# A change to a kernel

A Trainium2 kernel in raw Bass. Each change is traced through the code before it is run; then its result is given, and at the end why.

## The inputs

From the reference program:

~~~python
D_MODEL = 1024
BATCH = 1
SEQ = 512
DEPTH = 2
WIDTH_A = D_MODEL // 2
HEAD_DIM_A = 64
N_HEADS_A = WIDTH_A // HEAD_DIM_A
DILATED_BRANCHES = ((128, 1), (512, 4), (2048, 16))
ROPE_THETA = 10000.0
WIDTH_R = D_MODEL // 4
N_HEADS_R = 4
V_DIM_R = WIDTH_R // N_HEADS_R
QK_DIM_R = V_DIM_R // 2
RET_CHUNK = 128
WIDTH_G = D_MODEL // 4
N_HEADS_G = 4
V_DIM_G = WIDTH_G // N_HEADS_G
QK_DIM_G = V_DIM_G // 2
GLA_LOW_RANK = 16
GLA_TAU = 16.0
GLA_CHUNK = 64
MIX_WIDTH = WIDTH_A + WIDTH_R + WIDTH_G
PROJ_SIZES = (WIDTH_A, WIDTH_A, WIDTH_A,
              N_HEADS_R * QK_DIM_R, N_HEADS_R * QK_DIM_R, WIDTH_R, WIDTH_R,
              N_HEADS_G * QK_DIM_G, N_HEADS_G * QK_DIM_G, WIDTH_G, WIDTH_G, GLA_LOW_RANK)
PROJ_WIDTH = sum(PROJ_SIZES)
D_FF = 128 * ((8 * D_MODEL // 3 + 127) // 128)
CONV_WIDTH = 3
DEEPNORM_ALPHA = (2 * DEPTH) ** 0.25
DEEPNORM_BETA = (8 * DEPTH) ** -0.25
LN_EPS = 1e-5
HEAD_NORM_EPS = 1e-6
A_WIDTH = 512
A_CONV = 3
B_WIDTH = 512
def setup_inputs(seed=0):
    out = dict(first_inputs(seed))
    for name, value in second_inputs(seed + 1).items():
        if name != "x":
            out[name + "_2"] = value
    return out
def setup_inputs(seed=0):
    import zlib
    import numpy as np
    out = dict(_drawn_inputs(seed))
    spreads = {}
    factors = {'b_alpha': 5.006,
     'mix_scale': 3.635,
     'conv_b': 4.278,
     'ab_conv_b_bias_2': 5.798,
     'ab_ln_g_2': 2.968,
     'ab_ln_b_2': 7.905,
     'diff_lam_2': 2.88,
     'diff_norm_g_2': 3.28,
     'moe_br_g_2': 37.185,
     'moe_br_e_2': 21.751}
    for name, (base, spread) in spreads.items():
        noise = np.random.default_rng([zlib.crc32(name.encode()), seed]).standard_normal(out[name].shape)
        drawn = base * np.exp(spread * noise) if base else spread * noise
        out[name] = jnp.asarray(drawn.astype(out[name].dtype))
    for name, factor in factors.items():
        out[name] = (out[name] * factor).astype(out[name].dtype)
    return out
~~~

## The kernel

This version passes the check below. Parts that the changes do not touch are left out, as marked.

~~~python
from contextlib import ExitStack
import numpy as np
import concourse.bass as bass
from concourse import mybir
F32 = mybir.dt.float32
I32 = mybir.dt.int32
F32R = mybir.dt.float32r
ALU = mybir.AluOpType
ACT = mybir.ActivationFunctionType
AX_X = mybir.AxisListType.X
P = 128
SEQ = 512
D = 1024
DEPTH = 2
TT = SEQ // P
KD = D // P
BANK = 512
HEADS_A, HD_A = 8, 64
VHEAD = HD_A + 1
BIG = 3.0e38
HEADS_R, QK_R = 4, 32
# ... lines 22 to 33 left out
NEG = -1.0e30
# ... lines 35 to 37 left out
    half = dim // 2
# ... lines 39 to 46 left out
    parts = {}
# ... lines 48 to 59 left out
    kk = np.arange(P)[:, None]
# ... lines 61 to 74 left out
    def sem(self, name):
        s = self.nc.alloc_semaphore(f"{self.name}_{name}")
        self.sems.append(s)
        return s
    def sb(self, name, shape, dt=F32):
        return self.stack.enter_context(self.nc.sbuf_tensor(f"{self.name}_{name}", shape, dt))
# ... lines 81 to 89 left out
class Chain:
    def __init__(self, eng, sem):
        self.eng, self.sem, self.n = eng, sem, 0
    def link(self, ins):
        self.n += 1
        ins.then_inc(self.sem, 1)
        self.eng.wait_ge(self.sem, self.n)
def rounded(a):
    return a.bitcast(F32R)
def split_product(nc, out, st, mv, start, stop):
    nc.tensor.matmul(out, rounded(st[0]), rounded(mv[0]), start=start, stop=False)
    nc.tensor.matmul(out, rounded(st[0]), rounded(mv[1]), start=False, stop=False)
    return nc.tensor.matmul(out, rounded(st[1]), rounded(mv[0]), start=False, stop=stop)
class Weights:
    RING = 2
    SLOT = 2048
    def __init__(self, nc, G, name, loads):
        self.nc, self.G, self.loads = nc, G, loads
        sem = lambda n: nc.alloc_semaphore(f"{name}_{n}")
        self.loaded = [sem(f"w_loaded{r}") for r in range(self.RING)]
        self.high = sem("w_high")
        self.split = sem("w_split")
# ... lines 112 to 152 left out
        raw, high, low = [self.G[w][:, r, 0:n] for w in ("w_raw", "w_high", "w_low")]
# ... lines 154 to 159 left out
    def parts(self, s, col, n):
        return [self.G[w][:, s % self.RING, col:col + n] for w in ("w_high", "w_low")]
def k_slots(w, col, width, step=None, parts=2):
    n = KD // parts
    return [[(0, n, step or width, w(h * n * P, (h + 1) * n * P, col, col + width))] for h in range(parts)]
class Split:
    def __init__(self, nc, ph, G, turned, bank):
        self.nc, self.G, self.turned, self.bank = nc, G, turned, bank
        self.high, self.low = ph.sem("high_done"), ph.sem("low_done")
    def places(self, t, j):
        at = lambda a: a[:, 4 * j:4 * j + 4, t * P:(t + 1) * P]
# ... lines 171 to 189 left out
        ones_set = ph.sem("ones_set")
# ... lines 191 to 196 left out
        X, ps, ident = G["X"], G["ps"], G["ident"]
        split = Split(nc, ph, G, transposed, lambda t, j: ps[2 * t + j])
# ... lines 199 to 240 left out
    for c, (col, width, kind) in enumerate(PROJ_CHUNKS):
# ... lines 242 to 249 left out
        c, m, _, col = jobs[i]
# ... lines 251 to 254 left out
        c, m, kind, col = jobs[i]
# ... lines 256 to 267 left out
        evacuated = ph.sem("evacuated")
# ... lines 269 to 272 left out
        ps, XH, XL = G["ps"], G["XH"], G["XL"]
# ... lines 274 to 371 left out
    order = lambda hp: range(TT) if hp % 2 == 0 else reversed(range(TT))
    units = [(hp, t) for hp in range(HEADS_A // 2) for t in order(hp)]
# ... lines 374 to 380 left out
        ones_set = ph.sem("ones_set")
# ... lines 382 to 391 left out
        ps, ident = G["ps"], G["ident"]
# ... lines 393 to 461 left out
            def copy(i):
                n = units[i][1] + 1
                dve.wait_ge(turned, 2 * i + 2)
                if i >= 2:
                    dve.wait_ge(mixed, i - 1)
                nc.vector.tensor_copy(PT[:, 2 * (i % 2) + 1, 0:n, :], turn_bank(1)[:, 0:n * P].rearrange("p (k n) -> p k n", n=P)
                                      ).then_inc(copied_by_dve, 1)
# ... lines 469 to 489 left out
            def copy(i):
                n = units[i][1] + 1
                act.wait_ge(turned, 2 * i + 1)
                if i >= 2:
                    act.wait_ge(mixed, i - 1)
                nc.scalar.copy(PT[:, 2 * (i % 2), 0:n, :], turn_bank(0)[:, 0:n * P].rearrange("p (k n) -> p k n", n=P)
                               ).then_inc(copied_by_act, 1)
# ... lines 497 to 516 left out
        self.squares = ph.sb("head_squares", [P, c1 - c0])
# ... lines 518 to 523 left out
        V, y = self.nc.vector, self.by_head(self.Y[:, t, self.cols])
# ... lines 525 to 541 left out
    units = [(k, h) for k in range(TT) for h in range(HEADS_R)]
# ... lines 543 to 557 left out
        dve_step = ph.sem("dve_step")
# ... lines 559 to 565 left out
        ps, c = G["ps"], G["c"]
# ... lines 567 to 645 left out
        _, kd, grow, kt = gla_tables(G)
# ... lines 647 to 655 left out
        dve_step = ph.sem("dve_step")
# ... lines 657 to 665 left out
        ps, c = G["ps"], G["c"]
# ... lines 667 to 680 left out
                last = nc.tensor.transpose(ps[4][:, t * P:(t + 1) * P], kd[:, t * P:(t + 1) * P], G["ident"])
# ... lines 682 to 751 left out
        dve_step = ph.sem("dve_step")
# ... lines 753 to 756 left out
        ps, ident = G["ps"], G["ident"]
        heads = lambda a: a.rearrange("p (h e) -> p h e", h=HN)
        spread = lambda a: a.rearrange("p (h o) -> p h o", o=1).to_broadcast([P, HN, 64])
        split = Split(nc, ph, G, turned, lambda t, j: ps[2 * t + j])
# ... lines 761 to 834 left out
def output_norm_phase(nc, name, l, G, H, weights, g_dram, b_dram, next_weights=None):
    slots = len(weights.loads)
    with Phase(nc, name) as ph:
# ... lines 838 to 847 left out
        dve_step = ph.sem("dve_step")
# ... lines 849 to 854 left out
        ps, X, XL, XH, ident = G["ps"], G["X"], G["XL"], G["XH"], G["ident"]
        split = Split(nc, ph, G, turned, lambda t, j: ps[2 * t + j])
# ... lines 857 to 941 left out
def ffn_up_phase(nc, l, G, H, weights, next_weights):
# ... lines 943 to 949 left out
    with Phase(nc, "ffn_up") as ph:
# ... lines 951 to 957 left out
        mod_loaded = [ph.sem(f"mod_loaded{r}") for r in range(2)]
# ... lines 959 to 977 left out
        ps, XH, XL, ident = G["ps"], G["XH"], G["XL"], G["ident"]
# ... lines 979 to 1089 left out
    found, at = {}, 0
# ... lines 1091 to 1095 left out
    sb = lambda n, shape: ctx.enter_context(nc.sbuf_tensor(f"{name}_{n}", shape, F32))
    for n in ("XH", "XL"):
        G[n] = sb(n, [P, KD, SEQ])
    for n in ("w_raw", "w_high", "w_low"):
        G[n] = sb(n, [P, Weights.RING, Weights.SLOT])
# ... lines 1101 to 1133 left out
HEADS_C, HD_C = 8, 64
IDX_HEADS, IDX_DIM = 8, 32
TOPK = min(256, SEQ // 4)
HEADS_D, HD_D = 4, 64
# ... lines 1138 to 1149 left out
DROPPED = -3.0e38
# ... lines 1151 to 1167 left out
    parts = {}
# ... lines 1169 to 1182 left out
def norm_mod_phase(nc, name, G, g_dram, shift, scale, following=None, room=None, layer=None):
    with Phase(nc, name) as ph:
        gain = ph.sb("gain", [P, D])
        both = ph.sb("gain_scaled", [P, D])
        sq = ph.sb("squares", [P, D])
# ... lines 1188 to 1201 left out
        mod_loaded = [ph.sem(f"mod_loaded{r}") for r in range(3)]
        ps, X = G["ps"], G["X"]
        split = Split(nc, ph, G, turned, lambda t, j: ps[2 * t + j])
# ... lines 1205 to 1258 left out
                        last = nc.tensor.transpose(ps[2 * t + j][:, n * P:(n + 1) * P], h[:, t, k * P:(k + 1) * P], G["ident"])
# ... lines 1260 to 1270 left out
def conv_mix_phase(nc, G, weights, gate, router):
# ... lines 1272 to 1281 left out
    with Phase(nc, "conv_mix") as ph:
# ... lines 1283 to 1296 left out
        sq = ph.sb("squares", [P, 4, SEQ])
# ... lines 1298 to 1330 left out
        ps, X, XH, XL, ident = G["ps"], G["X"], G["XH"], G["XL"], G["ident"]
# ... lines 1332 to 1357 left out
        def _(pe):
# ... lines 1359 to 1396 left out
            def tile(s, t):
                toks = slice(t * P, (t + 1) * P)
                high, low = (ya_high_part, ya_low_part) if s < 2 else (XH, XL)
# ... lines 1400 to 1430 left out
        def _(act):
# ... lines 1432 to 1439 left out
            def make_diag(m):
                if m > 1:
                    act.wait_ge(diag_used, m - 1)
                for n in range(PE_TAPS):
                    col = 4 * (own_taps(m) + n) + m
# ... lines 1445 to 1587 left out
        for name, c0, c1 in (("g", 0, GROUPS), ("e", GROUPS, self.COLS)):
# ... lines 1589 to 1591 left out
class NormRoute:
    def __init__(self, nc, ph, G, router, gain, both, squares, rows, features):
        self.nc, self.G, self.router = nc, G, router
        self.gain, self.both, self.sq, self.rows, self.features = gain, both, squares, rows, features
# ... lines 1596 to 1620 left out
        self.nc.vector.scalar_tensor_tensor(self.both, self.G["mod"][:, 4 * D:5 * D], 1.0, self.gain, ALU.add, ALU.mult).then_inc(self.gain_done, 1)
# ... lines 1622 to 1628 left out
    def finish(self, dve, t):
# ... lines 1630 to 1637 left out
        self.nc.vector.tensor_tensor(self.rows(t), self.rows(t), self.G["mod"][:, 3 * D:4 * D], ALU.add).then_inc(self.shifted, 1)
# ... lines 1639 to 1643 left out
                last = self.nc.tensor.transpose(self.G["ps"][2 * t + j][:, n * P:(n + 1) * P], self.rows(t)[:, k * P:(k + 1) * P], self.G["ident"])
            last.then_inc(self.turned, 1)
    def copy(self, act, t):
        for j in range(2):
            act.wait_ge(self.turned, 2 * t + j + 1)
            self.nc.scalar.copy(self.features(j)[:, :, t * P:(t + 1) * P],
                                self.G["ps"][2 * t + j][:, :].rearrange("p (k n) -> p k n", k=4)).then_inc(self.copied, 1)
# ... lines 1651 to 1655 left out
            last = self.nc.tensor.matmul(self.G["ps"][LOGIT_BANK][:, t * Router.COLS:(t + 1) * Router.COLS],
                                         self.features(k // 4)[:, k % 4, t * P:(t + 1) * P], self.w[:, k, :],
                                         start=(k == 0), stop=(k == KD - 1))
        last.then_inc(self.routed, 1)
class RouterChain:
    def __init__(self, nc, ph, G, router, spare, late, early):
        self.nc, self.G, self.router = nc, G, router
        pairs = TOP_E * TT
        room = [late] + list(early)
# ... lines 1665 to 1680 left out
        self.half, self.pairs = kept(1), kept(1)
# ... lines 1682 to 1688 left out
        self.fine, self.eq, self.val, self.both, self.base = [passing(TT, EXPERTS) for _ in range(5)]
# ... lines 1690 to 1702 left out
        self.chosen = ph.sem("chosen")
# ... lines 1704 to 1712 left out
    def on_tensor(self, pe):
# ... lines 1714 to 1716 left out
        pe.wait_ge(self.chosen, 1)
        nc.tensor.matmul(self.RANK[:, 0:E], c2["before"], self.both[:, 0, :], start=True, stop=True, skip_group_check=True)
        nc.tensor.matmul(self.RANK[:, E:(TT + 1) * E], c2["ones"], flat(self.both[:, :, :]), start=True, stop=False, skip_group_check=True)
        nc.tensor.matmul(self.RANK[:, E:TT * E], c2["before"], flat(self.both[:, 1:TT, :]), start=False, stop=False, skip_group_check=True)
        for s in range(2, TT + 1):
            last = nc.tensor.matmul(self.RANK[:, s * E:(TT + 1) * E], c2["ones"], flat(self.both[:, 0:TT + 1 - s, :]), start=False, stop=s == TT,
                                    skip_group_check=True)
# ... lines 1724 to 1731 left out
        nc.tensor.matmul(self.COUNT[:, 0:BLOCKS], c2["ones"], self.valid[:, :], start=True, stop=True).then_inc(self.counted, 1)
# ... lines 1733 to 1738 left out
    def on_vector(self, dve):
        nc, G, c2 = self.nc, self.G, self.G["c2"]
        V = nc.vector
        self.chain = Chain(dve, self.step)
        link = self.chain.link
# ... lines 1744 to 1747 left out
        order = c2["index_e_less"]
        link(V.tensor_tensor(all3(self.L), G["ps"][LOGIT_BANK][:, 0:TT * Router.COLS].rearrange("p (t n) -> p t n", t=TT),
                             rows(self.router.b[:, :], Router.COLS), ALU.add))
# ... lines 1751 to 1770 left out
        V.tensor_tensor(all3(self.both), self.oh[:, 0, :, :], self.oh[:, 1, :, :], ALU.add).then_inc(self.chosen, 1)
# ... lines 1772 to 1781 left out
        link(V.tensor_tensor_scan(self.block_end[:, :], c2["ones"][:, 0:E], self.n_blocks[:, :], 0.0, ALU.mult, ALU.add))
# ... lines 1783 to 1806 left out
        V.tensor_scalar(self.valid[:, :], listed, 0.5, None, ALU.is_gt).then_inc(self.marked, 1)
# ... lines 1808 to 1818 left out
        V, G, link = self.nc.vector, self.G, self.chain.link
# ... lines 1820 to 1830 left out
        self.last, self.end = last, end
        self.parity = odd % 2
    def at(self, times, plus=0):
# ... lines 1834 to 1844 left out
    at = slice(block, block + 1) if isinstance(block, int) else bass.ds(block, 1)
# ... lines 1846 to 1866 left out
PLACES = UP_SLOTS + DOWN_SLOTS
KU = KD // 2
KDN = D_EXP // P // DOWN_SLOTS
class ExpertWeights:
    def __init__(self, nc, ctx, i, G):
# ... lines 1872 to 1875 left out
        self.raw = ctx.enter_context(nc.sbuf_tensor(f"expert{i}_w_raw", [P, self.own, slot], F32))
# ... lines 1877 to 1895 left out
def expert_phase(nc, i, G, weights, router):
    UP, DOWN, PARTS = UP_SLOTS, DOWN_SLOTS, PART_PLACES
    with Phase(nc, f"expert{i}") as ph:
# ... lines 1899 to 1901 left out
        low = ph.sb("w_low", [P, PARTS, Weights.SLOT])
# ... lines 1903 to 1925 left out
        ps, ident, d = G["ps"], G["ident"], G["d"]
# ... lines 1927 to 1931 left out
        def slot(e, n):
            if e.j is None and e.odd == 0 and n < UP:
                return n, n, 1
            number = e.at(PLACES, n - DOWN)
# ... lines 1936 to 2017 left out
        def _(pe):
            def turn_rows(e, half, first):
                n = 0 if first else e.at(2, 2)
                par = 0 if first else (e.parity + 1) % 2
                if half == 0:
                    pe.wait_ge(rows_loaded[par], 16 if first else e.halved(16, 3))
# ... lines 2024 to 2035 left out
            def up_slot(e, r):
# ... lines 2037 to 2042 left out
                for k in range(KU):
                    kk = half * KU + k
# ... lines 2045 to 2049 left out
            def down_slot(e, n, r):
# ... lines 2051 to 2056 left out
                for c in range(2):
                    for k in range(KDN):
                        kk = r * KDN + k
# ... lines 2060 to 2105 left out
        def _(act):
            def weight(e, n):
                number, place, loads = slot(e, n)
                act.wait_ge(loaded[place], loads * 16)
                if not (e.j is None and e.odd == 0 and n < PARTS):
                    act.wait_ge(used, number - PARTS + 1)
                nc.scalar.copy(rounded(high[:, part_of(e, n), :]), weights.place(place)).then_inc(w_high, 1)
# ... lines 2113 to 2118 left out
            def hidden_parts(e):
                act.wait_ge(hidden_turned, e.at(1))
                nc.scalar.copy(rounded(hh[:, :, :]), ps[HIDDEN_BANK][:, :].rearrange("p (k n) -> p k n", k=D_EXP // P)).then_inc(hidden_high, 1)
# ... lines 2122 to 2126 left out
            def down_rows(e):
# ... lines 2128 to 2131 left out
                nc.scalar.copy(y[:, par, 0:BANK], down_bank(0)[:, :]).then_inc(y_by_act, 1)
# ... lines 2133 to 2140 left out
        def _(dve):
            def weight(e, n):
                number, place, _ = slot(e, n)
                dve.wait_ge(w_high, number + 1)
# ... lines 2145 to 2162 left out
            def down_rows(e):
# ... lines 2164 to 2167 left out
                nc.vector.tensor_copy(y[:, par, BANK:D], down_bank(1)[:, :]).then_inc(y_by_dve, 1)
# ... lines 2169 to 2176 left out
class Combine:
# ... lines 2178 to 2209 left out
    def gate_pool(self, pool, t):
        u = self.rows[1][:, t, :]
        pool.wait_ge(self.summed, t + 1)
        self.nc.gpsimd.tensor_tensor(u, u, self.gate_row, ALU.mult).then_inc(self.gated_by_pool, 1)
    def add(self, dve, t):
# ... lines 2215 to 2218 left out
        X = self.G["X"][:, t, :]
        self.nc.vector.tensor_tensor(X, X, self.rows[1][:, t, :], ALU.add).then_inc(self.added, 1)
    def square(self, act, t):
# ... lines 2222 to 2224 left out
        self.nc.scalar.activation(self.squares, self.G["X"][:, t, :], ACT.Square, accum_out=self.ss[:, t:t + 1]).then_inc(self.squared, 1)
# ... lines 2226 to 2236 left out
def bias_norm_phase(nc, G, g_dram, shift, scale, following, layer):
# ... lines 2238 to 2247 left out
    with Phase(nc, "bias_norm") as ph:
# ... lines 2249 to 2270 left out
        dve_step = ph.sem("dve_step")
# ... lines 2272 to 2279 left out
        mod_loaded = [ph.sem(f"mod_loaded{r}") for r in range(3)]
# ... lines 2281 to 2299 left out
        def _(sp):
# ... lines 2301 to 2305 left out
            for r, (c0, c1) in enumerate(((D, 2 * D), (0, D), (2 * D, MOD))):
                sp.dma_start(G["mod"][:, c0:c1], row_of(G["mod_dram"][layer:layer + 1, c0:c1], c1 - c0)).then_inc(mod_loaded[r], 16)
# ... lines 2308 to 2313 left out
            sp.wait_ge(mod_loaded[2], 16)
# ... lines 2315 to 2317 left out
        def _(dve):
            V = nc.vector
            link = Chain(dve, dve_step).link
            def scale_rows(t):
# ... lines 2322 to 2326 left out
                if t % 2 == 1:
                    dve.wait_ge(scaled, t + 1)
                    dve.wait_ge(mod_loaded[1], 16)
# ... lines 2330 to 2345 left out
            V.tensor_tensor(rounded(part[:, :, 1, :]), wide[:, :, :], part[:, :, 0, :], ALU.subtract).then_inc(parts_done, 1)
            hits = 0
            for p in range(PAIRS):
                for half in range(1 if by_sign[p] else 2):
# ... lines 2350 to 2352 left out
                    V.tensor_scalar(rounded(hit[:, hits % RING_DVE, :]), pos[:, :], reach[:, j:j + 1], None, ALU.is_le).then_inc(hit_done, 1)
                    hits += 1
                if p == 1:
                    dve.wait_ge(gain_loaded, 16)
                    dve.wait_ge(mod_loaded[0], 16)
# ... lines 2358 to 2365 left out
        def _(pool):
            pool.wait_ge(mod_loaded[1], 16)
# ... lines 2368 to 2371 left out
        def _(pe):
            def turn_rows(t):
                pe.wait_ge(by_dve if t % 2 else by_pool, t // 2 + 1)
                for j in range(2):
                    if t >= 2:
                        pe.wait_ge(split.low, 2 * (t - 2) + j + 1)
# ... lines 2378 to 2440 left out
COL_QC, COL_KC, COL_VC, COL_QI = 0, 512, 1024, 1536
COL_KI = COL_QI + IDX_HEADS * IDX_DIM
COL_WI = COL_KI + IDX_DIM
COL_QD = COL_WI + IDX_HEADS
COL_KD, COL_VD = COL_QD + 512, COL_QD + 1024
# ... lines 2446 to 2473 stand in the diff
    shift, scale = mod(0), mod(1)
    with Phase(nc, "attn_project") as ph:
        ph.sems += weights.sems
        gain, squares = [S["VD"][:, j:j + 2, :].rearrange("p m n -> p (m n)") for j in (0, 2)]
# ... lines 2478 to 2480 left out
        mod_loaded = [ph.sem(f"mod_loaded{r}") for r in range(3)]
        scaled = ph.sem("scaled")
# ... lines 2483 to 2489 stand in the diff
        qi = ph.sb("q_index", [P, 2, SEQ])
        ki = ph.sb("k_index", [P, SEQ])
        wi = ph.sb("w_index", [P, TT, IDX_HEADS])
# ... lines 2493 to 2497 left out
        score = ph.sb("score", [P, 2, SEQ])
        top8 = ph.sb("top8", [P, 8])
        pos_loaded = ph.sem("pos_loaded")
        product_done = ph.sem("product_done")
        evacuated = ph.sem("evacuated")
# ... lines 2503 to 2505 left out
        dve_step = ph.sem("dve_step")
        ps, XH, XL, d = G["ps"], G["XH"], G["XL"], G["d"]
        last_user = lambda s: ((product_done, number(s // SLOTS, len(chunks[s // SLOTS]) - 1) + 1) if s % SLOTS == SLOTS - 1
# ... lines 2509 to 2511 left out
        def _(sp):
# ... lines 2513 to 2520 stand in the diff
            weights.load(sp, 2 * Weights.RING)
            sp.wait_ge(combine.added, TT)
            mod_part(2 * D, MOD).then_inc(mod_loaded[2], 16)
            weights.load(sp)
            sp.wait_ge(mod_loaded[2], 16)
        @block.tensor
        def _(pe):
# ... lines 2528 to 2534 stand in the diff
                                 start=True, stop=True, tile_position=(r, 0)).then_inc(index_done, 1)
            def turn_rows(t):
# ... lines 2537 to 2540 left out
                for j in range(2):
                    if t >= 2:
                        pe.wait_ge(split.low, 2 * (t - 2) + j + 1)
# ... lines 2544 to 2547 left out
            def values(t, half):
                pe.wait_ge(weights.split, half + 1)
                pe.wait_ge(split.low, 2 * t + half + 1)
# ... lines 2551 to 2559 left out
            for t in range(TT):
                values(t, 0)
                if t + 1 < TT:
                    turn_rows(t + 1)
                values(t, 1)
            for s in range(SLOTS, N_SLOTS):
                c, half = s // SLOTS, s % SLOTS
                pe.wait_ge(weights.split, s + 1)
# ... lines 2568 to 2599 stand in the diff
            def rectify(u):
                t, h = units[u]
# ... lines 2602 to 2616 left out
            split.high_part(act, 2)
            combine.square(act, 3)
# ... lines 2619 to 2632 stand in the diff
                        if name == "VC":
# ... lines 2634 to 2640 stand in the diff
        @block.gpsimd
        def _(pool):
            def shift_rows(t):
                pool.wait_ge(scaled, t + 1)
# ... lines 2645 to 2655 stand in the diff
        def _(dve):
            V = nc.vector
            link = Chain(dve, dve_step).link
            def scale_rows(t):
                combine.scale(dve, t, rows[:, t, :], both[:, :]).then_inc(scaled, 1)
                if t == 0:
                    dve.wait_ge(scaled, 1)
                    dve.wait_ge(mod_loaded[1], 16)
                    V.tensor_tensor(rows[:, t, :], rows[:, t, :], shift, ALU.add).then_inc(by_dve, 1)
            dve.wait_ge(gain_loaded, 16)
            dve.wait_ge(mod_loaded[0], 16)
# ... lines 2667 to 2686 left out
            dve.wait_ge(pos_loaded, 32)
            link(V.tensor_copy(pos[:, :], pos_i[:, :]))
# ... lines 2689 to 2710 stand in the diff
        SL = ph.sb("scores", [P, 2, 2, SEQ])
        PR = ph.sb("probs", [P, 2, 2, SEQ])
        PT = ph.sb("probs_t", [P, 4, TT, P])
        neg_max = ph.sb("neg_max", [P, 2 * N])
        inv_sum = ph.sb("inv_sum", [P, N, 2])
        bias_loaded = [ph.sem(f"bias_loaded{r}") for r in range(3)]
        consts_set = ph.sem("consts_set")
        scores_done = ph.sem("scores_done")
        max_done = ph.sem("max_done")
        exp_done = ph.sem("exp_done")
        turned = ph.sem("turned")
        copied_by_act = ph.sem("turned_copied_by_act")
        copied_by_dve = ph.sem("turned_copied_by_dve")
# ... lines 2724 to 2729 stand in the diff
        turn_bank = lambda m: ps[4 + m]
# ... lines 2731 to 2733 left out
        def _(sp):
            for i, (hp, t) in enumerate(units):
                if i >= 3:
                    sp.wait_ge(max_done, 2 * (i - 3) + 2)
                for m in range(2):
                    sp.dma_start(bias[:, i % 3, m, :], G["bias_dram"][(2 * hp + m) * TT + t, :, :]).then_inc(bias_loaded[i % 3], 16)
        @block.gpsimd
        def _(pool):
            nc.gpsimd.tensor_copy(rounded(S["ident"][:, :]), ident).then_inc(consts_set, 1)
            ones = S["VC"][:, :, :].rearrange("p k (h e) -> p k h e", e=VHEAD)[:, :, :, HD_C:VHEAD]
            nc.gpsimd.memset(ones, 1.0).then_inc(consts_set, 1)
        @block.tensor
        def _(pe):
            def scores(i):
                hp, t = units[i]
                for m in range(2):
                    r = HD_C * m
                    if i >= 2:
                        pe.wait_ge(max_done, 2 * (i - 2) + m + 1)
                    nc.tensor.matmul(score_bank(i, m)[:, :], S["QC"][r:r + HD_C, hp, t * P:(t + 1) * P], S["KC"][r:r + HD_C, hp, :],
# ... lines 2754 to 2759 stand in the diff
            def turn(i):
                for m in range(2):
# ... lines 2762 to 2764 left out
                    for k in range(TT):
                        last = nc.tensor.transpose(turn_bank(m)[:, k * P:(k + 1) * P], PR[:, i % 2, m, k * P:(k + 1) * P], ident)
                    last.then_inc(turned, 1)
            def mix(i):
                hp, t = units[i]
                if i == 0:
                    pe.wait_ge(consts_set, 2)
                if i >= 2:
                    pe.wait_ge(out_done, i - 1)
                for m in range(2):
                    pe.wait_ge(copied[m], i + 1)
                    for k in range(TT):
                        last = nc.tensor.matmul(mix_bank(i)[:, m * VHEAD:(m + 1) * VHEAD], PT[:, 2 * (i % 2) + m, k, :],
                                                pair_values(S["VC"], k, 2 * hp + m), start=(k == 0), stop=(k == TT - 1))
# ... lines 2779 to 2787 left out
        def _(dve):
# ... lines 2789 to 2797 left out
            def copy(i):
                dve.wait_ge(turned, 2 * i + 2)
                if i >= 2:
                    dve.wait_ge(mixed, i - 1)
                nc.vector.tensor_copy(PT[:, 2 * (i % 2) + 1, :, :], turn_bank(1)[:, :].rearrange("p (k n) -> p k n", n=P)
                                      ).then_inc(copied_by_dve, 1)
            def finish(i):
                hp, t = units[i]
# ... lines 2806 to 2808 left out
                nc.vector.reciprocal(inv, both[:, :, HD_C:VHEAD]).then_inc(inv_done, 1)
# ... lines 2810 to 2815 stand in the diff
                if i >= 1:
# ... lines 2817 to 2822 stand in the diff
        @block.scalar
        def _(act):
            def copy(i):
                act.wait_ge(turned, 2 * i + 1)
                if i >= 2:
                    act.wait_ge(mixed, i - 1)
                nc.scalar.copy(PT[:, 2 * (i % 2), :, :], turn_bank(0)[:, :].rearrange("p (k n) -> p k n", n=P)).then_inc(copied_by_act, 1)
# ... lines 2830 to 2840 left out
def differential_phase(nc, G, S):
    units = [(h, t) for h in range(HEADS_D) for t in range(TT)]
    N = len(units)
    VW = 2 * HD_D
    with Phase(nc, "differential") as ph:
        bias = ph.sb("bias", [P, 4, SEQ])
        SL = ph.sb("scores", [P, 3, 2, SEQ])
        PR = ph.sb("probs", [P, 4, 2, SEQ])
# ... lines 2849 to 2854 stand in the diff
        coef = ph.sb("second_coef", [P, N])
# ... lines 2856 to 2861 left out
        sq = ph.sb("squares", [P, VW])
# ... lines 2863 to 2866 left out
        lam_loaded = ph.sem("lam_loaded")
        lam_summed = ph.sem("lam_summed")
        lam_exp_done = ph.sem("lam_exp_done")
        dve_step = ph.sem("dve_step")
        scores_done = ph.sem("scores_done")
        max_done = ph.sem("max_done")
        exp_done = ph.sem("exp_done")
        coef_done = ph.sem("coef_done")
# ... lines 2875 to 2883 left out
        ps, ident, d = G["ps"], G["ident"], G["d"]
# ... lines 2885 to 2887 left out
        def _(sp):
            sp.dma_start(lam[:, :, :], d["diff_lam_2"][0:1, :, :].to_broadcast([P, 4, HD_D])).then_inc(lam_loaded, 16)
            sp.dma_start(gain[:, :], row_of(d["diff_norm_g_2"][0:1, :], VW)).then_inc(lam_loaded, 16)
            for u, (h, t) in enumerate(units):
                if u >= 4:
                    sp.wait_ge(max_done, 2 * (u - 3))
                sp.dma_start(bias[:, u % 4, :], G["bias_dram"][(HEADS_C + h) * TT + t, :, :]).then_inc(bias_loaded[u % 4], 16)
        @block.gpsimd
        def _(pool):
            def scale_second(u):
                pool.wait_ge(coef_done, u + 1)
                if u >= 2:
                    pool.wait_ge(attn_done, u - 1)
                nc.gpsimd.tensor_scalar(second[:, u % 2, :], PR[:, u % 4, 1, :], coef[:, u:u + 1], None, ALU.mult).then_inc(second_done, 1)
            for u in range(N):
                scale_second(u)
        @block.tensor
        def _(pe):
            def scores(u):
                h, t = units[u]
                for m in range(2):
                    r = HD_D * m
                    if u >= 2:
                        pe.wait_ge(max_done, 2 * (u - 2) + m + 1)
                    nc.tensor.matmul(ps[2 * (u % 2) + m][:, :], S["QD"][r:r + HD_D, h, t * P:(t + 1) * P], S["KD"][r:r + HD_D, h, :],
                                     start=True, stop=False)
                for m in range(2):
                    nc.tensor.matmul(ps[2 * (u % 2) + m][:, :], rounded(S["ident"][:, :]), rounded(S["causal"][:, t, :]),
                                     start=False, stop=True).then_inc(scores_done, 1)
            def turn(u):
# ... lines 2918 to 2920 left out
                for k in range(TT):
                    last = nc.tensor.transpose(ps[4 + u % 2][:, k * P:(k + 1) * P], attn[:, u % 2, k * P:(k + 1) * P], ident)
                last.then_inc(turned, 1)
            def mix(u):
                h, t = units[u]
# ... lines 2926 to 2941 left out
        def _(dve):
# ... lines 2943 to 2962 left out
            for u in range(N):
# ... lines 2964 to 2969 left out
                                           ALU.add, ALU.min, neg_max[:, u, m:m + 1]).then_inc(max_done, 1)
                if u >= 1:
# ... lines 2972 to 2977 stand in the diff
            dve.wait_ge(std_done, 1)
# ... lines 2979 to 2983 left out
            def copy(u):
                act.wait_ge(turned, u + 1)
                if u >= 2:
                    act.wait_ge(mixed, u - 1)
                nc.scalar.copy(PT[:, u % 2, :, :], ps[4 + u % 2][:, :].rearrange("p (k n) -> p k n", n=P)).then_inc(turned_copied, 1)
# ... lines 2989 to 3014 left out
def attn_out_phase(nc, G, Y, weights, gate, room, router):
    with Phase(nc, "attn_out") as ph:
# ... lines 3017 to 3024 left out
        part, rows, features, gains = room
# ... lines 3026 to 3036 left out
        def _(pe):
# ... lines 3038 to 3053 left out
            for s in range(slots - 2):
                pe.wait_ge(weights.split, s + 1)
                for t in range(TT):
                    if s == 0:
                        pe.wait_ge(split.low, 2 * t + 2)
# ... lines 3059 to 3150 left out
def second_block(nc, G):
    d = G["d"]
    mod = lambda n: G["mod"][:, n * D:(n + 1) * D]
    rows_of = lambda w: (lambda r0, r1: w[0, r0:r1, :].rearrange("(k p) n -> p k n", p=P))
    routers = [Router(nc, G["second"], i, G) for i in range(DEPTH)]
    with ExitStack() as ctx:
        parts_room(nc, ctx, G, "conv")
        w_in = conv_weights(nc, G)
        bias_norm_phase(nc, G, d["norm_g_2"][0, 0:1, :], mod(0), mod(1), w_in, 0)
        conv_mix_phase(nc, G, w_in, mod(2), routers[0])
    moe(nc, 0, G, routers[0])
    with ExitStack() as ctx:
        sb = lambda name, shape: ctx.enter_context(nc.sbuf_tensor(name, shape, F32))
        names = ("QC", "KC", "QD", "KD", "VD")
        room = sb("attn_room", [P, len(names), 4, SEQ])
# ... lines 3166 to 3171 stand in the diff
            rows = lambda j: room[:, j:j + 2, :, :].rearrange("p j m n -> p (j m n)").rearrange("p (t n) -> p t n", t=TT)
# ... lines 3173 to 3180 stand in the diff
            rows = room[:, 1:3, :, :].rearrange("p j m n -> p (j m n)").rearrange("p (t n) -> p t n", t=TT)
            attn_out_phase(nc, G, S["Y"], w_out, mod(2), (S["QC"], rows, room[:, 3:5, :, :], S["VC"].rearrange("p m n -> p (m n)")), routers[1])
    moe(nc, 1, G, routers[1])
    combine_final_phase(nc, G, mod(5))
def build(nc, d, parts, parts2):
    with ExitStack() as ctx:
        G = {"d": d}
        G["ps"] = [ctx.enter_context(nc.psum_tensor(f"bank{i}", [P, BANK], F32)) for i in range(8)]
# ... lines 3189 to 3239 left out
~~~

## The check

Each version is built for the chip and then run in the instruction-level simulator with its race detector on. The run must end, and the outputs must be finite and agree with the reference within bounds. A version can fail by a data race, a semaphore race, a deadlock, NaN or inf, wrong values, a read of memory that it has not written, or a refusal by the build. The simulator fills memory that was never written with NaN and refuses most reads of bytes that still belong to an earlier tile.

## Change 1, to the kernel above

~~~diff
--- before.py
+++ after.py
@@ -2446,28 +2446,34 @@
 ATTN_CHUNKS = [("QC", COL_QC, FM), ("KC", COL_KC, FM), ("VC", COL_VC, TM), ("QD", COL_QD, FM), ("KD", COL_KD, FM),
                ("VD", COL_VD, TM)]
 K_AT = IDX_HEADS * IDX_DIM
-W_AT = K_AT + P
-FIRST_STEP = W_AT + IDX_HEADS
+KW = IDX_DIM + IDX_HEADS
+INDEX_COLS = K_AT + KW
 def attn_weights(nc, G):
     w = lambda r0, r1, c0, c1: G["d"]["cd_w_in_2"][0, r0:r1, c0:c1].rearrange("(k p) n -> p k n", p=P)
-    values = k_slots(w, COL_VC, BANK)
-    pieces = [(0, COL_QI, COL_KI)] + [(K_AT + g * IDX_DIM, COL_KI, COL_WI) for g in range(4)] + [(W_AT, COL_WI, COL_QD)]
-    n = KD // 2
-    first = [[(at, n, FIRST_STEP, w(h * n * P, (h + 1) * n * P, c0, c1)) for at, c0, c1 in pieces] for h in range(2)]
-    return Weights(nc, G, "attn_project", values + first + [s for name, col, _ in ATTN_CHUNKS if name != "VC" for s in k_slots(w, col, BANK)])
+    order = [(COL_VC, BANK), (COL_QI, INDEX_COLS)] + [(col, BANK) for name, col, _ in ATTN_CHUNKS if name != "VC"]
+    return Weights(nc, G, "attn_project", [s for col, width in order for s in k_slots(w, col, width)])
+ROUNDS = (4, 5, 7)
+def choose(V, link, s, top8, rounds):
+    for n in range(rounds):
+        link(V.max(top8, s))
+        link(V.match_replace(s, top8, s, DROPPED))
+def mark_chosen(V, link, s, S, t):
+    link(V.tensor_scalar(s, s, DROPPED / 2, NEG, ALU.is_gt, ALU.mult))
+    return link(V.tensor_tensor(rounded(S["chosen"][:, t, :]), s, S["causal"][:, t, :], ALU.add))
 def attn_project_phase(nc, G, S, weights, room, g_dram, layer):
     chunks = [[("VC", t) for t in range(TT)]]
-    chunks += [[("QI", 0), ("QI", 1), ("KI", 0)] + [("WI", t) for t in range(TT)]]
+    chunks += [[("QI", 0), ("QI", 1), ("KW", 0)]]
     chunks += [[(name, m) for m in range(4)] for name, _, _ in ATTN_CHUNKS if name != "VC"]
     N_FIRST = len(chunks[0]) + len(chunks[1])
     number = lambda c, n: 4 * c + n if c < 2 else N_FIRST + 4 * (c - 2) + n
-    bank = lambda c, n: n if c != 1 or n < 3 else n + 1
+    bank = lambda c, n: n
+    W_BANK = 3
     kinds = {name: kind for name, _, kind in ATTN_CHUNKS}
     SLOTS = 2
     KS = KD // SLOTS
     N_SLOTS = SLOTS * len(chunks)
     units = [(t, h) for t in range(TT) for h in range(IDX_HEADS)]
-    PER_JOB = IDX_HEADS // 4
+    PER_JOB = IDX_HEADS // 2
     INDEX_AT = {4: 0, 7: 1, 9: 2, 12: 3}
     index_tile = lambda s: INDEX_AT.get(s)
     mod = lambda n: G["mod"][:, n * D:(n + 1) * D]
@@ -2483,7 +2489,11 @@
         by_pool = ph.sem("shifted_by_pool")
         by_dve = ph.sem("shifted_by_dve")
         turned = ph.sem("turned")
-        combine = Combine(nc, ph, G, mod(5), room, [2, 3], squares)
+        combine = Combine(nc, ph, G, mod(5), room, [], squares)
+        w_rows = ph.sb("w_index_rows", [IDX_HEADS, SEQ])
+        ki_copied = ph.sem("k_index_copied")
+        w_turned = ph.sem("w_index_turned")
+        wi_done = ph.sem("w_index_done")
         rows = room[0]
         turn_bank = lambda t, j: G["ps"][4 + (2 * t + j) % 4]
         split = Split(nc, ph, G, turned, turn_bank)
@@ -2513,8 +2523,8 @@
             sp.dma_start(gain[:, :], row_of(g_dram, D)).then_inc(gain_loaded, 16)
             mod_part = lambda c0, c1: sp.dma_start(G["mod"][:, c0:c1], row_of(G["mod_dram"][layer:layer + 1, c0:c1], c1 - c0))
             mod_part(D, 2 * D).then_inc(mod_loaded[0], 16)
+            mod_part(0, D).then_inc(mod_loaded[1], 16)
             weights.load(sp, Weights.RING)
-            mod_part(0, D).then_inc(mod_loaded[1], 16)
             sp.dma_start(pos_i[:, :], row_of(d["positions_2"][0:1, :], SEQ)).then_inc(pos_loaded, 16)
             sp.dma_start(posq_i[:, :], d["positions_2"][0, :].rearrange("(t p) -> p t", p=P),
                          allow_slow_non_contiguous=True).then_inc(pos_loaded, 16)
@@ -2528,7 +2538,9 @@
             def index(u):
                 t, h = units[u]
                 r = IDX_DIM * (h % 4)
-                pe.wait_ge(evacuated, N_FIRST)
+                if u == 0:
+                    pe.wait_ge(ki_copied, 4)
+                    pe.wait_ge(split.low, 2 * TT)
                 if u >= 4:
                     pe.wait_ge(relu_done, u - 3)
                 nc.tensor.matmul(ps[4 + h % 4][:, :], qi[r:r + IDX_DIM, h // 4, t * P:(t + 1) * P], ki[r:r + IDX_DIM, :],
@@ -2568,32 +2580,36 @@
                 for n, (name, m) in enumerate(chunks[c]):
                     if half == 0 and c >= 3:
                         pe.wait_ge(evacuated, number(c, n) - 3)
+                    elif half == 0 and c == 2 and n < 3:
+                        pe.wait_ge(evacuated, number(1, n) + 1)
                     elif half == 0 and c == 2:
-                        pe.wait_ge(evacuated, number(1, n) + 1)
-                    elif half == 0 and n < 3:
+                        pe.wait_ge(wi_done, 1)
+                    elif half == 0:
                         pe.wait_ge(evacuated, n + 1)
-                    elif half == 0:
-                        pe.wait_ge(split.low, 2 * TT)
                     out = ps[bank(c, n)]
                     for kk in range(KS):
                         k = half * KS + kk
                         flags = (k == 0, k == KD - 1)
                         tok = [a[:, k, m * P:(m + 1) * P] for a in (XH, XL)]
                         features = [a[:, k, :] for a in (XH, XL)]
-                        if name == "WI":
-                            last = split_product(nc, out[:, 0:IDX_HEADS], tok, weights.parts(s, kk * FIRST_STEP + W_AT, IDX_HEADS), *flags)
-                        elif name == "KI":
-                            last = split_product(nc, out[:, :], weights.parts(s, kk * FIRST_STEP + K_AT, P), features, *flags)
+                        if name == "KW":
+                            last = split_product(nc, out[0:KW, :], weights.parts(s, kk * INDEX_COLS + K_AT, KW), features, *flags)
                         elif kinds.get(name) == TM:
                             last = split_product(nc, out[:, :], tok, weights.parts(s, kk * BANK, BANK), *flags)
                         else:
-                            last = split_product(nc, out[:, :], weights.parts(s, kk * (FIRST_STEP if c == 1 else BANK) + m * P, P), features, *flags)
+                            last = split_product(nc, out[:, :], weights.parts(s, kk * (INDEX_COLS if c == 1 else BANK) + m * P, P), features, *flags)
                     if half == SLOTS - 1:
                         last.then_inc(product_done, 1)
                     elif n == len(chunks[c]) - 1:
                         last.then_inc(weights.used, 1)
-                    if index_tile(s) is not None:
-                        for h in range(PER_JOB * n, PER_JOB * (n + 1)):
+                    if index_tile(s) == 0 and n == 0:
+                        pe.wait_ge(evacuated, N_FIRST)
+                        for t in range(TT):
+                            last = nc.tensor.transpose(ps[W_BANK][:, t * IDX_HEADS:(t + 1) * IDX_HEADS], w_rows[:, t * P:(t + 1) * P],
+                                                       G["ident"][0:IDX_HEADS, 0:IDX_HEADS])
+                        last.then_inc(w_turned, 1)
+                    if index_tile(s) is not None and n >= 2:
+                        for h in range(PER_JOB * (n - 2), PER_JOB * (n - 1)):
                             index(index_tile(s) * IDX_HEADS + h)
         @block.scalar
         def _(act):
@@ -2619,14 +2635,19 @@
             split.high_part(act, 3)
             for s in range(N_SLOTS):
                 c, half = s // SLOTS, s % SLOTS
+                if index_tile(s) == 0:
+                    act.wait_ge(w_turned, 1)
+                    nc.scalar.copy(wi[:, :, :], ps[W_BANK][:, 0:TT * IDX_HEADS].rearrange("p (t h) -> p t h", t=TT)).then_inc(wi_done, 1)
                 if index_tile(s) is not None:
                     for h in range(IDX_HEADS):
                         rectify(index_tile(s) * IDX_HEADS + h)
                 if half == SLOTS - 1:
                     for n, (name, m) in enumerate(chunks[c]):
                         act.wait_ge(product_done, number(c, n) + 1)
-                        if name == "WI":
-                            nc.scalar.copy(wi[:, m, :], ps[bank(c, n)][:, 0:IDX_HEADS]).then_inc(evacuated, 1)
+                        if name == "KW":
+                            nc.scalar.copy(w_rows[:, :], ps[bank(c, n)][IDX_DIM:KW, :]).then_inc(evacuated, 1)
+                            for g in range(4):
+                                nc.scalar.copy(ki[g * IDX_DIM:(g + 1) * IDX_DIM, :], ps[bank(c, n)][0:IDX_DIM, :]).then_inc(ki_copied, 1)
                             continue
                         if name == "VD":
                             act.wait_ge(weighted, len(units))
@@ -2634,7 +2655,7 @@
                             nc.scalar.copy(S[name][:, m, :].rearrange("p (h e) -> p h e", e=VHEAD)[:, :, 0:HD_C],
                                            ps[bank(c, n)][:, :].rearrange("p (h e) -> p h e", e=HD_C)).then_inc(evacuated, 1)
                             continue
-                        dest = {"QI": qi[:, m, :], "KI": ki[:, :]}[name] if c == 1 else S[name][:, m, :]
+                        dest = qi[:, m, :] if name == "QI" else S[name][:, m, :]
                         nc.scalar.copy(dest, ps[bank(c, n)][:, :]).then_inc(evacuated, 1)
                 if s + 2 < N_SLOTS:
                     weights.split_high(act, s + 2, last_user)
@@ -2645,11 +2666,8 @@
                 pool.wait_ge(mod_loaded[1], 16)
                 nc.gpsimd.tensor_tensor(rows[:, t, :], rows[:, t, :], shift, ALU.add).then_inc(by_pool, 1)
             combine.gather(pool)
-            shift_rows(1)
-            combine.gate_pool(pool, 2)
-            combine.gate_pool(pool, 3)
-            shift_rows(2)
-            shift_rows(3)
+            for t in range(1, TT):
+                shift_rows(t)
             for s in range(2, N_SLOTS):
                 weights.split_low(pool, s)
         @block.vector
@@ -2689,22 +2707,21 @@
             link(V.tensor_copy(posq[:, :], posq_i[:, :]))
             for t in range(TT):
                 link(V.tensor_scalar(rounded(S["causal"][:, t, :]), pos[:, :], posq[:, t:t + 1], NEG, ALU.is_gt, ALU.mult))
-            dve.wait_ge(evacuated, N_FIRST)
-            for t in range(TT):
-                s = score[:, t % 2, :]
+            dve.wait_ge(wi_done, 1)
+            for t in range(TT):
+                s = score[:, t % 2, :] if t < TT - 1 else S["score"][:, :]
                 for h in range(IDX_HEADS):
                     u = t * IDX_HEADS + h
                     dve.wait_ge(relu_done, u + 1)
                     V.scalar_tensor_tensor(s, relu[:, u % 4, :], wi[:, t, h:h + 1], S["causal"][:, t, :] if h == 0 else s,
                                            ALU.mult, ALU.add).then_inc(weighted, 1)
                     dve.wait_ge(weighted, u + 1)
-                for n in range(TOPK // 8):
-                    link(V.max(top8[:, :], s))
-                    link(V.match_replace(s, top8[:, :], s, DROPPED))
-                link(V.tensor_scalar(s, s, DROPPED / 2, NEG, ALU.is_gt, ALU.mult))
-                link(V.tensor_tensor(rounded(S["chosen"][:, t, :]), s, S["causal"][:, t, :], ALU.add))
+                if t < TT - 1:
+                    choose(V, link, s, top8[:, :], TOPK // 8)
+                    mark_chosen(V, link, s, S, t)
+            choose(V, link, S["score"][:, :], top8[:, :], ROUNDS[0])
 def chosen_attention_phase(nc, G, S):
-    units = [(hp, t) for hp in range(HEADS_C // 2) for t in range(TT)]
+    units = [(hp, t) for hp in range(HEADS_C // 2) for t in range(TT - 1)] + [(hp, TT - 1) for hp in range(HEADS_C // 2)]
     N = len(units)
     with Phase(nc, "chosen") as ph:
         bias = ph.sb("bias", [P, 3, 2, SEQ])
@@ -2724,6 +2741,8 @@
         copied = (copied_by_act, copied_by_dve)
         mixed = ph.sem("mixed")
         inv_done = ph.sem("inv_done")
+        top8 = ph.sb("top8", [P, 8])
+        dve_step = ph.sem("dve_step")
         out_done = ph.sem("out_done")
         ps, ident = G["ps"], G["ident"]
         score_bank = lambda i, m: ps[2 * (i % 2) + m]
@@ -2754,6 +2773,8 @@
                                      start=True, stop=False)
                 if i == 0:
                     pe.wait_ge(consts_set, 1)
+                if t == TT - 1:
+                    pe.wait_ge(dve_step, 2 * ROUNDS[2] + 2)
                 for m in range(2):
                     nc.tensor.matmul(score_bank(i, m)[:, :], rounded(S["ident"][:, :]), rounded(S["chosen"][:, t, :]),
                                      start=False, stop=True).then_inc(scores_done, 1)
@@ -2810,6 +2831,7 @@
                 dve.wait_ge(inv_done, i + 1)
                 nc.vector.tensor_tensor(S["Y"][:, t, 2 * hp * HD_C:2 * (hp + 1) * HD_C].rearrange("p (h e) -> p h e", e=HD_C),
                                         both[:, :, 0:HD_C], inv.to_broadcast([P, 2, HD_C]), ALU.mult).then_inc(out_done, 1)
+            link = Chain(dve, dve_step).link
             for i in range(N):
                 for m in range(2):
                     softmax_max(i, m)
@@ -2817,6 +2839,10 @@
                     copy(i - 1)
                 if i >= 2:
                     finish(i - 2)
+                if 1 <= i <= ROUNDS[2]:
+                    choose(nc.vector, link, S["score"][:, :], top8[:, :], 1)
+                if i == ROUNDS[2] + 1:
+                    mark_chosen(nc.vector, link, S["score"][:, :], S, TT - 1)
             copy(N - 1)
             finish(N - 2)
             finish(N - 1)
@@ -2849,6 +2875,7 @@
         second = ph.sb("second_part", [P, 2, SEQ])
         attn = ph.sb("attn", [P, 2, SEQ])
         PT = ph.sb("attn_t", [P, 2, TT, P])
+        top8 = ph.sb("top8", [P, 8])
         neg_max = ph.sb("neg_max", [P, N, 2])
         row_sum = ph.sb("row_sum", [P, N, 2])
         inv = ph.sb("inv_sum", [P, N, 2])
@@ -2972,6 +2999,8 @@
                     weigh(u - 1)
                 if u >= 2:
                     combine(u - 2)
+                if u % 3 == 1:
+                    choose(V, link, S["score"][:, :], top8[:, :], 1)
             weigh(N - 1)
             combine(N - 2)
             combine(N - 1)
@@ -3166,6 +3195,7 @@
         S = {n: room[:, j, :, :] for j, n in enumerate(names)}
         S["VC"] = sb("attn_values", [P, 4, HEADS_C * VHEAD])
         S["causal"], S["chosen"] = sb("attn_causal", [P, TT, SEQ]), sb("attn_chosen", [P, TT, SEQ])
+        S["score"] = sb("attn_score", [P, SEQ])
         with ExitStack() as parts:
             parts_room(nc, parts, G, "attn")
             w_in = attn_weights(nc, G)
@@ -3173,8 +3203,8 @@
             attn_project_phase(nc, G, S, w_in, (rows(0), rows(2)), d["norm_g_2"][1, 0:1, :], 1)
         S["Y"] = sb("attn_mixed", [P, TT, D])
         S["ident"] = sb("attn_ident", [P, P])
+        differential_phase(nc, G, S)
         chosen_attention_phase(nc, G, S)
-        differential_phase(nc, G, S)
         with ExitStack() as parts:
             parts_room(nc, parts, G, "attn_out")
             w_out = row_weights(nc, "attn_out", rows_of(d["cd_w_out_2"]), KD, G)
~~~

### Trace

1. The hunks, in the diff's order.
   - Weights: the index slot becomes 256 + 40 = 296 contiguous columns. `ROUNDS`, `choose` and `mark_chosen` are new.
   - Chunk 1 becomes QI0, QI1, KW. `bank` becomes n, `W_BANK` = 3, `PER_JOB` = 4.
   - Project phase: `w_rows` [8, 512] and semaphores `ki_copied`, `w_turned`, `wi_done` are added. Combine gets `[]`.
   - SP: `mod_part(0, D)` moves before the weight load.
   - PE: `index` waits change, chunk 2 waits change, KW is one product into 40 partitions, and there are four transposes into bank 3.
   - ACT: copies of `w_rows`, `ki` and `wi`. Pool: both `gate_pool` calls go.
   - DVE: row tile 3 is scored into `S["score"]`, with 4 rounds.
   - Chosen phase: unit order, `top8`, `dve_step`, a PE wait, 7 rounds and the mark.
   - Differential phase: `top8` and 5 rounds.
   - Top level: `S["score"]` is added, and `differential_phase` is called before `chosen_attention_phase`.

2. Does the weight slot fit and match? COL_QI = 1536, COL_KI = 1792, COL_WI = 1824, COL_QD = 1832, so 296 columns from 1536 are exactly QI, KI, WI. Each half has 4 k rows: 4 × 296 = 1184, below SLOT = 2048. KW reads `kk * INDEX_COLS + 256`, 40 wide, ending at column 296. The numbers agree.

3. Counting chunk 1: N_FIRST = 4 + 3 = 7. `number(1, 2)` = 6 and `number(2, 0)` = 7. For c = 1, the half 0 jobs wait `evacuated` >= n + 1, which is the VC product of the same bank. For c = 3, n = 0 the wait is 11 − 3 = 8, which is QC0 out of bank 0. For c = 2 the waits on `evacuated` for banks 0 to 2 are counts 5, 6 and 7.

4. KW and `ki`. The count 7 comes from the copy of `ps[2][32:40, :]` to `w_rows`, yet the four `ki` copies still read `ps[2][0:32, :]` after it. Can QC2 (c = 2, n = 2) overwrite bank 2 with only `evacuated` >= 7?
   - The diff prints, for c == 2 and n < 3, only `pe.wait_ge(evacuated, number(1, n) + 1)`. No `ki_copied` wait stands there.
   - In slot 4, however, n = 0 is followed by transposes waiting `evacuated` 7 and incrementing `w_turned`. Then n = 1 runs, and n = 2 writes bank 2. The first `index`, with the `ki_copied` 4 wait, comes only after the n = 2 product.
   - ACT issues the w_rows copy, then four ki copies. PE, once it sees 7, issues 4 transposes, 12 matmuls of QC1 and then QC2 into bank 2. No wait in the printed PE lines orders the ki copies before QC2.
   - The wait `weights.split, s + 1` for slot 4 precedes them. Does it order anything? The high part of slot 4 is issued by ACT at iteration s = 2, before the chunk 1 evacuations in iteration 3, so it does not.
   This leaves the reads of bank 2 by ACT and the write by PE unordered: a candidate data race.

5. Checking the candidate against the ACT order. ACT iteration s = 3 does the c = 1 evacuations, then `split_high(s + 2 = 5)`. Iteration 4 copies `wi`. PE at slot 4 half 0 needs split 5, supplied by ACT's iteration 2 and Pool. The transposes precede QC1, and QC1 waits `evacuated` 6, already met. Nothing waits for the ki copies before QC2. `ki_copied` appears in PE only inside `index` at u == 0, and `index` runs at n >= 2 after the product. A race on bank 2 is therefore open by the printed lines. PSUM collision rules are per bank × quadrant, and QC2 writes all 128 partitions, including 0 to 31.

6. How likely is it in time? Four ACT copies of 512 columns cost about (172 + 512)/1.2 ns each, about 2.3 µs together. Between count 7 and QC2 stand four small transposes and 12 matmuls of 512 columns, about 2.6 µs if warm, more in fp32. A detector working on orderings would flag it regardless. One working on overlapping times might not.

7. `wi` path: transposes take [8, 128] with an 8 × 8 identity into [128, 8] in bank 3 at columns 8t. Bank 3 last held VC3, evacuated at count 4. QC3 waits `wi_done`, which ACT posts at the start of iteration 4, before any `rectify`. No cycle appears. DVE waits `wi_done` before reading `wi`.

8. Is every removed gate replaced? With `[]`, Combine presumably gates all rows elsewhere. Its lines are left out, and the verdict does not rest on them.

9. Rounds for tile 3: TOPK/8 = 16 and 4 + 5 + 7 = 16. Differential: u % 3 == 1 over 16 units gives 1, 4, 7, 10, 13, five rounds. Chosen: i = 1 to 7, mark at i = 8. Chained increments are 14 + 2 = 16 = 2 × 7 + 2, and the first t = 3 unit is i = 12. PE's wait for 16 can be met from earlier DVE work.

10. Swap of the phases: who writes `S["ident"]` before differential's `rounded(S["ident"][:, :])`?
   - The only printed writer is in the chosen phase: `nc.gpsimd.tensor_copy(rounded(S["ident"][:, :]), ident).then_inc(consts_set, 1)`.
   - `S["ident"]` is allocated right before `differential_phase(nc, G, S)`, with no write between.
   - Differential's Pool block is printed whole and only runs `scale_second`. Its `scores` has no wait for an identity. The diff adds only `top8` and `choose` there.
   - Parts of its DVE and ACT blocks are left out, but those lines are unchanged and served a kernel where chosen ran first.
   So the first causal-mask matmul, unit 0, reads an identity nobody has written. The bytes are fresh or held the closed `parts_room` buffers. This is certain on every schedule.

11. Other products of the swap: `S["causal"]` is complete from the project phase. The ones columns of VC are written and read in chosen. `S["score"]` is carried across phases and touched by DVE alone. No second missing writer is seen.

12. Ranking. The bank 2 overlap of step 4 would come earlier in the run, but the four transposes and QC1 stand between and a detector may see the reads finished. The unwritten `S["ident"]` is certain at differential's first mask matmul. The forecast is a read of memory never written, or still holding an earlier tile's data, with a race on bank 2 as the main alternative.

Verdict before the run: it reads memory that it has not written, or goes out of bounds (chance of passing: 3 in 100).

### Result

The version failed with a data race.

~~~text
PsumBankConflict: PSUM bank conflict (core 0): PE WRITE(bank2) and the earlier Activation READ(bank2) both use PSUM bank 2, partitions 0-31, and nothing orders them: the earlier instruction is Activation instruction #966 and engine PE is only synchronized with Activation instructions through #962.
Prior Instruction I-14076 : ACT TensorCopy out=[dt.float32@attn_project_k_index_set+49152:[[512, 32], [1, 512]]] in=[dt.float32@bank2_set:[[512, 32], [1, 512]]]  update:S[attn_project_k_index_copied]++1
Current Instruction I-13457 :  PE Matmult wait:S[attn_project_evacuated]>=7 out=[dt.float32@bank2_set:[[512, 128], [1, 512]]] in=[dt.float32r@attn_XH_set:[[4096, 128], [1, 512]], dt.float32r@attn_w_high_set+256:[[4096, 128], [1, 128]]] start_tensor_calc=True stop_tensor_calc=False tile_size=(128, 128) tile_position=(0, 0) 
~~~

## Trying a fix

Step 4 found it. ACT #966 is the fourth `ki` copy, offset 49152 = 96 × 512; PE is synchronized through #962, likely the `w_rows` copy counted by `evacuated` 7. QC2 needs `ki_copied` 4. Step 10's unwritten `S["ident"]` needs a writer and a wait too.

~~~diff
--- before.py
+++ after.py
@@ -2583,4 +2583,6 @@
                     elif half == 0 and c == 2 and n < 3:
                         pe.wait_ge(evacuated, number(1, n) + 1)
+                        if n == 2:
+                            pe.wait_ge(ki_copied, 4)
                     elif half == 0 and c == 2:
                         pe.wait_ge(wi_done, 1)
@@ -2892,4 +2894,5 @@
         rstd = ph.sb("rstd", [P, N])
         bias_loaded = [ph.sem(f"bias_loaded{r}") for r in range(4)]
+        ident_set = ph.sem("ident_set")
         lam_loaded = ph.sem("lam_loaded")
         lam_summed = ph.sem("lam_summed")
@@ -2927,4 +2930,5 @@
                     pool.wait_ge(attn_done, u - 1)
                 nc.gpsimd.tensor_scalar(second[:, u % 2, :], PR[:, u % 4, 1, :], coef[:, u:u + 1], None, ALU.mult).then_inc(second_done, 1)
+            nc.gpsimd.tensor_copy(rounded(S["ident"][:, :]), ident).then_inc(ident_set, 1)
             for u in range(N):
                 scale_second(u)
@@ -2939,4 +2943,6 @@
                     nc.tensor.matmul(ps[2 * (u % 2) + m][:, :], S["QD"][r:r + HD_D, h, t * P:(t + 1) * P], S["KD"][r:r + HD_D, h, :],
                                      start=True, stop=False)
+                if u == 0:
+                    pe.wait_ge(ident_set, 1)
                 for m in range(2):
                     nc.tensor.matmul(ps[2 * (u % 2) + m][:, :], rounded(S["ident"][:, :]), rounded(S["causal"][:, t, :]),
~~~

QC2 now starts after all four `ki` copies, which ACT issues without needing slot 4, so no cycle arises. Pool writes `S["ident"]` before its first `scale_second`, and PE waits for it before the first mask product; the chosen phase rewrites the same values. The remaining risk lies in left-out lines: the gating of rows 2 and 3, the differential chain's `link` counts and the semaphore total. Chance of passing: 83 in 100.

The patched version passed the check.

The run confirms that both mends together pass; neither was tested alone, so the `S["ident"]` hunks are not proven necessary, and nothing was run on a chip. The bank 2 wait cures the missing order with no more than QC2 needs: its overlap with the `ki` copies goes, which the bank could not allow. The `ki_copied` wait in `index` and the later `S["ident"]` copy in the chosen phase are now redundant, but harmless.

## Why change 1 failed

The rule is the message's "nothing orders them": the PSUM page of the Trainium skill keeps two engines apart by bank × quadrant. Before the change, one copy of all 128 partitions evacuated `KI` and raised `evacuated`, so the same wait covered the bank's only reader.

For `S["ident"]` the rule is that some writer must come before the first read in the new order of the phases, inside the moved phase or ahead of it. The chosen phase, then first, had supplied it.

On a chip the order is missing too, and overlap would raise `PSUM_COLLISION` or corrupt `ki`. Whether the copies outlast four transposes and 12 matmuls was not measured.

The trace in hindsight. Steps 4 and 5 reached the cause. Step 6 rightly said that a detector working on orderings would flag it regardless, but went wrong in leaving room for the other kind with "One working on overlapping times might not", and step 12 then ranked the race below `S["ident"]` because "a detector may see the reads finished". That made an ordering fault depend on durations, although the check is stated to run a race detector. The absent order holds on every schedule. The project phase also runs before `differential_phase`, so this fault is met first, as step 12 itself noted. The times of step 6 could speak only for a chip.

The second fault, step 10, stands by the code: the only printed writer of `S["ident"]` was in the chosen phase, now called second. No run shows that failure, since the first run stopped before it and the patched version mends both.

To carry over. When one PSUM bank gains several readers in an evacuation, check that the bank's next writer is ordered after all of them; where one engine issues them in order, a wait for the last is enough. Rank a missing order by where it comes in the run, not by estimated durations. When phases are swapped, look for a writer, ahead of the first read in the new order, of every buffer that the moved phase reads.
